# A change to a kernel

A Trainium2 kernel in Tile for eight cores. Each change is traced through the code before it is run; then its result is given, and at the end why.

## The inputs

From the reference program:

~~~python
D_MODEL = 2048
BATCH = 1
SEQ = 256
DEPTH = 2
GRID_W = 64
MIX_WIDTH = D_MODEL
DIFF_HEADS = 8
DIFF_QK_DIM = MIX_WIDTH // (4 * DIFF_HEADS)
DIFF_V_DIM = 2 * DIFF_QK_DIM
DIFF_W = DIFF_HEADS * DIFF_V_DIM
NA_HEADS = 8
NA_HEAD_DIM = MIX_WIDTH // (2 * NA_HEADS)
NA_W = NA_HEADS * NA_HEAD_DIM
NA_WIN_ROWS = 8
NA_WIN_COLS = 16
IN_COLS = 3 * DIFF_W + 3 * NA_W
D_FF = 4 * D_MODEL
ROPE_THETA = 10000.0
EPS = 1e-6
Q_BLOCK = 128
kernel_name = "hybrid_diffattn_natten_encoder"
_drawn_inputs = setup_float32
def setup_float32(seed: int = 0) -> dict:
    key = jax.random.key(0)
    ks = jax.random.split(key, 15)
    f32 = jnp.float32
    nrm = lambda k, shape, sc: jax.random.normal(k, shape, f32) * sc
    return {
        "x": nrm(ks[0], (BATCH, SEQ, D_MODEL), 1.0),
        "attn_norm": 1.0 + nrm(ks[1], (DEPTH, D_MODEL), 0.05),
        "w_in": nrm(ks[2], (DEPTH, D_MODEL, IN_COLS), D_MODEL ** -0.5),
        "lambda_q1": nrm(ks[3], (DEPTH, DIFF_QK_DIM), 0.1),
        "lambda_k1": nrm(ks[4], (DEPTH, DIFF_QK_DIM), 0.1),
        "lambda_q2": nrm(ks[5], (DEPTH, DIFF_QK_DIM), 0.1),
        "lambda_k2": nrm(ks[6], (DEPTH, DIFF_QK_DIM), 0.1),
        "diff_subln": 1.0 + nrm(ks[7], (DEPTH, DIFF_V_DIM), 0.05),
        "na_norm": 1.0 + nrm(ks[8], (DEPTH, NA_W), 0.05),
        "na_rpb": nrm(ks[9], (DEPTH, NA_HEADS, 2 * NA_WIN_ROWS - 1, 2 * NA_WIN_COLS - 1), 0.1),
        "w_out": nrm(ks[10], (DEPTH, MIX_WIDTH, D_MODEL), MIX_WIDTH ** -0.5),
        "mlp_norm": 1.0 + nrm(ks[11], (DEPTH, D_MODEL), 0.05),
        "w_mlp_in": nrm(ks[12], (DEPTH, D_MODEL, D_FF), D_MODEL ** -0.5),
        "w_mlp_out": nrm(ks[13], (DEPTH, D_FF, D_MODEL), D_FF ** -0.5),
        "final_norm": 1.0 + nrm(ks[14], (D_MODEL,), 0.05),
    }
def setup_float32(seed=0):
    import zlib
    import numpy as np
    out = dict(_drawn_inputs(seed))
    spreads = {}
    factors = {}
    for name, (base, spread) in spreads.items():
        noise = np.random.default_rng([zlib.crc32(name.encode()), seed]).standard_normal(out[name].shape)
        drawn = base * np.exp(spread * noise) if base else spread * noise
        out[name] = __import__('jax').numpy.asarray(drawn.astype(out[name].dtype))
    for name, factor in factors.items():
        out[name] = (out[name] * factor).astype(out[name].dtype)
    return out
def setup_inputs():
    return {k: jnp.asarray(v).astype(jnp.bfloat16) for k, v in setup_float32(0).items()}
~~~

## The kernel

This version passes the check below. Parts that the changes do not touch are left out, as marked.

~~~python
import math
import numpy as np
import ml_dtypes
import concourse.bass as bass
from concourse import mybir
BF = mybir.dt.bfloat16
F32 = mybir.dt.float32
Act = mybir.ActivationFunctionType
Alu = mybir.AluOpType
AX = mybir.AxisListType
GROUPS = [list(range(8))]
ALL = ("core_a", "core_b", "hbm")
PAIR = ("core_a", "core_b")
EPS = 1e-6
D = 2048
def input_shard_spec():
    return {
        "w_out": (None, None, ALL),
        "w_mlp_in": (None, None, ALL),
        "w_mlp_out": (None, ALL, None),
        "mlp_norm": (None, ALL),
        "final_norm": (ALL,),
        "na_norm": (None, PAIR),
        "na_rpb": (None, PAIR, None, None),
    }
def _tables():
# ... lines 27 to 50 left out
    win = np.tile(win, (2, 4)).astype(np.float32)
# ... lines 52 to 54 left out
    one = np.ones((128, 256), np.float32)
# ... lines 56 to 69 left out
def kernel(tc, ins, outs):
# ... lines 71 to 76 left out
    U16 = mybir.dt.uint16
# ... lines 78 to 84 left out
    ):
        def bank(tag, dt=F32):
            return psp.tile([128, 512 if dt == F32 else 1024], dt, name="bk" + tag, tag="bk" + tag)
        gates = {}
        def after(inst, gate):
            gates.setdefault(gate, []).append(inst)
        def sync_dep(inst, on, why):
            tc.add_manual_dep(
                inst.ins, on.ins.name,
                mybir.DependencyInfo(mybir.DependencyClass.Sync, mybir.DependencyReason.DATA),
                reason=why,
            )
        def open_gate(gate, inst):
            for g in gates.pop(gate, []):
                sync_dep(g, inst, gate)
        shr = cst.tile([128, 640], BF, name="shr")
        nc.scalar.dma_start(out=shr[:, 0:128], in_=shared_d[:, 0:128])
        ident, flip, perm = (shr[:, i * 128:i * 128 + 128] for i in range(3))
        sel_all, sel_na = shr[0:16, 384:512], shr[0:16, 512:640]
        vrow = cst.tile([28, 128], BF, name="vrow")
        nc.scalar.dma_start(out=vrow[0:16], in_=ins["attn_norm"][0].rearrange("(k p) -> k p", p=128))
        xin = [wk.tile([128, D], BF, name=f"xin{t}", tag="big", bufs=3) for t in range(2)]
        def load_x(t, half, queue):
            queue.dma_start(
                out=xin[t][:, half * 1024:half * 1024 + 1024],
                in_=ins["x"][0, t * 128:(t + 1) * 128, half * 1024:half * 1024 + 1024],
            )
# ... lines 112 to 115 left out
        pid_sp = nc.sync.partition_id()
        pid_gp = nc.gpsimd.partition_id()
        lams = cst.tile([8, 64], BF, name="lams")
        wdma = []
        def wload(out, in_, gate=None, depth=4):
            i = nc.sync.dma_start(out=out, in_=in_)
            if len(wdma) >= depth:
                sync_dep(i, wdma[-depth], "depth")
            if gate:
                after(i, gate)
            wdma.append(i)
        def load_layer(l):
            w = {}
# ... lines 129 to 131 left out
            for ch in range(2):
                tl = wp.tile([128, 8, 2, 256], BF, name=f"wqk{l}{ch}", tag="w")
                for kk in range(8):
# ... lines 135 to 137 left out
                    wload(tl[:, kk], src, depth=8)
                w["qk"].append(tl)
            if l == 0:
                nc.sync.dma_start(out=kc[:, 0:512], in_=kind_d[s_, :, 0:512].rearrange("s p c -> p (s c)"))
                nc.sync.dma_start(out=shr[:, 128:640], in_=shared_d[:, 128:640])
                nc.sync.dma_start(out=sm[:], in_=small_d[s_].rearrange("s p c -> p (s c)"))
            tl = wp.tile([128, 16, 256], BF, name=f"wv{l}", tag="w")
# ... lines 145 to 151 left out
            tl = wp.tile([128, 16, 256], BF, name=f"wout{l}", tag="w")
# ... lines 153 to 158 left out
            for ch in range(4):
                tl = wp.tile([128, 16, 256], BF, name=f"m1{l}{ch}", tag="w")
                for kk in range(0, 16, 4):
                    wload(tl[:, kk:kk + 4], src[:, kk:kk + 4, ch * 256:ch * 256 + 256],
                          {(0, 1, 4): "m0", (0, 2, 4): "x0", (1, 0, 0): "y11", (1, 0, 12): "n1"}.get((l, ch, kk)))
                w["m1"].append(tl)
            w["m2"] = []
            src = ins["w_mlp_out"][l].rearrange("(k p) c -> p k c", p=128)
            for ch in range(4):
                tl = wp.tile([128, 8, 512], BF, name=f"m2{l}{ch}", tag="w")
                for kk in range(0, 8, 2):
                    wload(tl[:, kk:kk + 2], src[:, kk:kk + 2, ch * 512:ch * 512 + 512],
                          f"x{l}" if l == 1 and ch == 0 and kk == 0 else None)
                w["m2"].append(tl)
            return w
        kc = cst.tile([128, 768], BF, name="kc")
        cos, sin, neg = (kc[:, i * 256:(i + 1) * 256] for i in range(3))
        sm = cst.tile([128, 8], F32, name="sm")
        fdiff, expn, fna = sm[:, 2:3], sm[:, 3:4], sm[:, 4:5]
        weights = [load_layer(0)]
        def load_late(gate):
            def late(out, in_):
                after(nc.gpsimd.dma_start(out=out, in_=in_), gate)
            late(
                out=vrow[16:18],
# ... lines 184 to 187 left out
            late(out=vrow[26:28], in_=ins["diff_subln"][:, :])
            late(
                out=xown[:],
                in_=ins["x"][0].rearrange("(t p) (r c) -> p t r c", p=128, c=256)[:, :, bass.ds(pid_gp, 1), :].rearrange("p t r c -> p t (r c)"),
            )
        onesb = cst.tile([128, 128], BF, name="onesb")
        nc.vector.memset(onesb[:], 1.0)
        onesf = cst.tile([128, 128], F32, name="onesf")
        nc.vector.memset(onesf[:], 1.0)
        epst = cst.tile([128, 1], F32, name="epst")
        nc.vector.memset(epst[:], EPS)
        identf = cst.tile([128, 128], F32, name="identf")
        gv0 = cst.tile([128, 16], F32, name="gv0")
        gv1 = cst.tile([128, 28], F32, name="gv1")
        WARM_T, WARM_W, WARM_M = 0, 0, 8
        def warm(p, n):
            for _ in range(n):
                nc.tensor.matmul(p[:, :128], onesb[:], onesb[:], start=True, stop=True)
        def spread_first():
            p = bank("b", BF)
            nc.tensor.transpose(p[:, 0:16], vrow[0:16], ident[0:16, 0:16])
            nc.vector.tensor_copy(gv0[:], p[:, 0:16])
        def spread_rest():
            p = bank("b", BF)
            nc.tensor.transpose(p[:, 0:28], vrow[:], ident[0:28, 0:28])
            nc.vector.tensor_copy(gv1[:], p[:, 0:28])
        def gvec(kind, l):
            o = {"attn": 14 + 2 * l, "mlp": 18 + 2 * l, "na": 22 + 2 * l}[kind]
            return gv1[:, o:o + 2]
        geff, lamv = [], []
        def layer_gains(l):
            linit = 0.8 - 0.6 * math.exp(-0.3 * l)
            g = cst.tile([128, 2], F32, name=f"geff{l}")
            s1 = wk.tile([128, 1], F32, name="s1")
            nc.vector.tensor_scalar(out=s1[:], in0=gv1[:, 26 + l:27 + l], scalar1=fdiff, scalar2=1.0 - linit, op0=Alu.mult, op1=Alu.mult)
            nc.vector.tensor_scalar(out=g[:], in0=gvec("na", l), scalar1=fna, scalar2=s1[:], op0=Alu.mult, op1=Alu.add)
            geff.append(g)
        lamex = {}
        def lambda_product():
            p = bank("b", BF)
            nc.tensor.transpose(p[0:64, 0:8], lams[:], ident[0:8, 0:8])
            lt = wk.tile([64, 2, 2, 2], BF, name="lamt", bufs=1)
            nc.vector.tensor_copy(lt[:], p[0:64, 0:8].rearrange("p (m s l) -> p m s l", m=2, s=2))
            pr = wk.tile([64, 2, 2], F32, name="lampr", bufs=1)
            nc.vector.tensor_tensor(pr[:], lt[:, :, 0], lt[:, :, 1], op=Alu.mult)
            lamex["pr"] = pr
        def lambda_exp():
            p = bank("b")
            nc.tensor.matmul(p[:, 0:4], onesf[0:64], lamex["pr"][:].rearrange("p m l -> p (m l)"), start=True, stop=True)
            ex = wk.tile([128, 2, 2], F32, name="lamex", bufs=1)
            nc.scalar.activation(ex[:], p[:, 0:4].rearrange("p (m l) -> p m l", m=2), Act.Exp)
            for l in range(2):
                lamex[l] = ex[:, :, l]
        def layer_lambda(l):
            linit = 0.8 - 0.6 * math.exp(-0.3 * l)
            ex = lamex[l]
            lv = cst.tile([128, 2], F32, name=f"lamv{l}")
            nc.vector.memset(lv[:, 0:1], 1.0)
            df = wk.tile([128, 1], F32, name="lamdf")
            nc.vector.tensor_sub(df[:], ex[:, 1:2], ex[:, 0:1])
            nc.vector.tensor_scalar(out=lv[:, 1:2], in0=df[:], scalar1=-linit, scalar2=fdiff, op0=Alu.add, op1=Alu.mult)
            lamv.append(lv)
        flipf = cst.tile([128, 128], BF, name="flipf")
        xres = [cst.tile([128, 2, 128], F32, name=f"xres{t}") for t in range(2)]
        def init_res(t):
            p = bank("b", BF)
            for j in range(2):
                nc.tensor.transpose(p[:, j * 128:j * 128 + 128], xown[:, t, j * 128:j * 128 + 128], ident)
            nc.vector.tensor_copy(xres[t][:], p[:, 0:256].rearrange("p (j c) -> p j c", j=2))
        rn = rx.tile([128, 2, 2, 8, 132], BF, name="rn")
        recv, bufs_ = {}, [rn[:]]
        for t in range(2):
            recv["n", t] = rn[:, t, :, :, 0:128]
            recv["f", t] = rn[:, t]
            for nm in "mxy":
                tl = rx.tile([128, 2, 8, 128], BF, name=f"r{nm}{t}")
                recv[nm, t] = tl[:]
                bufs_.append(tl[:])
            for nm in "MXN":
                tl = rx.tile([16, 128], BF, name=f"r{nm}{t}s")
                recv[nm, t] = tl[:]
                bufs_.append(tl[:])
        def sem_name(n):
            if n[:3] in (("y", 1, 0), ("n", 1, 0)):
                return n[:3]
            return n
        group = {}
        for l in range(2):
            for t in range(2):
                todo = [("m", l, t, 0), ("M", l, t), ("m", l, t, 1), ("X", l, t), ("N", l, t)]
                todo += [(nm, l, t, j) for nm in "xyn" for j in range(2)]
                if (l, t) == (1, 1):
                    todo.append(("y", l, t, 2))
                for n in todo:
                    if n[:2] != ("N", 1):
                        group.setdefault(sem_name(n), []).append(n)
        def kt(t, k):
            return recv["n", t][:, k % 2, k // 2]
        def x0(k, t=slice(None)):
            return recv["y", k // 8].rearrange("p j r c -> p (j r) c").rearrange("p (k t) c -> p k t c", t=2)[:, k % 8, t]
        KORD = list(range(0, 16, 2)) + list(range(1, 16, 2))
        with tc.collective(replica_groups=GROUPS, shared_outs=bufs_, sems=len(group)) as cc:
            sem = dict(zip(group, cc.sems))
            sent = {}
            rp = cst.tile([128, 2, 2, 6, 64], BF, name="rp")
            rpb = ins["na_rpb"]
            def load_rpb(l, gate=None):
                for h in range(2):
                    base = rpb[l, h]
                    for r in range(2):
                        src = bass.AP(base.tensor, base.offset + (5 - r) * 31 + 15 - 63, [[1, 64], [31, 6], [1, 64]])
                        i = nc.gpsimd.dma_start(out=rp[r * 64:r * 64 + 64, l, h], in_=src)
                        if gate:
                            after(i, gate)
            rpms = [cst.tile([128, 2, 256], BF, name=f"rpm{t}") for t in range(2)]
            rpm = {}
            def mask_rpb(l, t):
                rpm[l, t] = rpms[t]
                src = rp[:, l, :, 2 - 2 * t:6 - 2 * t].rearrange("p h a b -> p h (a b)")
                nc.gpsimd.tensor_scalar_mul(rpm[l, t][:], src, fna)
                nc.gpsimd.tensor_tensor(rpm[l, t][:], rpm[l, t][:], neg.unsqueeze(1).to_broadcast([128, 2, 256]), op=Alu.add)
            xown = cst.tile([128, 2, 256], BF, name="xown")
            gfin = cst.tile([128, 256], BF, name="gfin")
            def send(n, dst, src, **pattern):
                g = sem_name(n)
                inc = cc.remote_dma_broadcast_einops(dst, src, remote_sem=sem[g], **pattern)
                sent.setdefault(g, []).append((inc, dst))
                if len(sent[g]) == len(group[g]):
                    cc.wait_inc(sem[g], sum(i for i, _ in sent[g]), acquire=[d for _, d in sent[g]])
            def gather(n, dst, src):
                send(n, dst, src, repeat="R p f -> S p R f")
            def scatter(n, dst, src):
                send(n, dst, src, rearrange="R p S f -> S p R f")
            def row_sum(sqs):
                p = bank("b")
                for i, s in enumerate(sqs):
                    nc.tensor.matmul(p[0:64, 0:128], onesb[:, 0:64], s, start=i == 0, stop=i == len(sqs) - 1)
                return p
            def row_send(n, p):
                rw = wk.tile([64, 128], BF, name="rowp", bufs=3)
                nc.vector.tensor_copy(rw[:], p[0:64, 0:128])
                i = nc.vector.tensor_sub(rw[32:33], p[32:33, 0:128], rw[32:33])
                if n == ("N", 0, 1):
                    open_gate("n1", i)
                send(n, recv[n[0], n[2]], rw[0:64:32], repeat="R p f -> S (R p) f")
            def row_get(n, count, sel, column=False):
                src = recv[n[0], n[2]]
                p = bank("b")
                nc.tensor.matmul(p[:, 0:128], sel, src, start=True, stop=True)
                if column:
                    nc.tensor.matmul(p[:, 128:129], src, sel[:, 0:1], start=True, stop=True)
                w = 129 if column else 128
                ln = wk.tile([128, 129], F32, name="lnr")
                nc.scalar.activation(ln[:, :w], p[:, :w], Act.Ln, bias=epst[:], scale=1.0 / count)
                rb = wk.tile([128, 129], F32, name="rb", bufs=4)
                nc.scalar.activation(rb[:, :w], ln[:, :w], Act.Exp, scale=-0.5)
                return rb
            def first_tr(g, t):
                p = bank("b", BF)
                for k in range(4):
                    nc.tensor.transpose(p[:, k * 128:(k + 1) * 128], xin[t][:, (g * 4 + k) * 128:(g * 4 + k + 1) * 128], ident)
                return p
            def first_x(g, t, eng, p=None):
                p = p or first_tr(g, t)
                dst = recv["y", g // 2].rearrange("p j r c -> p (j r) c").rearrange("p (k t) c -> p k t c", t=2)[:, g % 2 * 4:g % 2 * 4 + 4, t]
                src = p[:, :512].rearrange("p (k c) -> p k c", k=4)
                if eng:
                    for k in range(4):
                        nc.scalar.activation(dst[:, k], src[:, k], Act.Copy, scale=gv0[:, g * 4 + k:g * 4 + k + 1])
                else:
                    gb = gv0[:, g * 4:g * 4 + 4].unsqueeze(2).to_broadcast([128, 4, 128])
                    nc.vector.tensor_tensor(dst, src, gb, op=Alu.mult)
            ss0 = wk.tile([128, 2, 2], F32, name="ss0", bufs=1)
            def first_squares(t, half):
                junk = wk.tile([128, D], BF, name="junk", tag="big", bufs=3)
                nc.scalar.activation(junk[:, 0:1024], xin[t][:, half * 1024:half * 1024 + 1024], Act.Square, accum_out=ss0[:, t, half:half + 1])
            def first_stat(t):
                ss = wk.tile([128, 1], F32, name="ssr")
                nc.vector.tensor_add(ss[:], ss0[:, t, 0:1], ss0[:, t, 1:2])
                ln = wk.tile([128, 1], F32, name="ln1")
                nc.scalar.activation(ln[:], ss[:], Act.Ln, bias=epst[:], scale=1.0 / D)
                rs = wk.tile([128, 1], F32, name=f"rs{t}", bufs=1)
                nc.scalar.activation(rs[:], ln[:], Act.Exp, scale=-0.5)
                return rs
            def first_diag(rs):
                dg = wk.tile([128, 128], F32, name="dg")
                nc.scalar.activation(dg[:], identf[:], Act.Copy, scale=rs[:])
                return dg
            def first_bcast(dgs):
                p = bank("b")
                for t in range(2):
                    nc.tensor.matmul(p[:, t * 128:t * 128 + 128], onesf[:], dgs[t][:], start=True, stop=True)
                return p
            def first_tables(p):
                both = wk.tile([128, 2, 256], BF, name="tball", bufs=1)
                rb = p[:, 0:256].unsqueeze(1).to_broadcast([128, 2, 256])
                nc.vector.tensor_tensor(both[:], rb, kc[:, 0:512].rearrange("p (s k) -> p s k", s=2), op=Alu.mult)
                return both
            def first_mix(raw, kr, qm, both, pk, pq):
                a = wk.tile([128, 3, 256], BF, name="ropea2", bufs=1)
                b = wk.tile([128, 3, 256], BF, name="ropeb2", bufs=1)
                qq = wk.tile([128, 2, 128], BF, name="qrope")
                tq = both[:, :, 0:128].unsqueeze(2).to_broadcast([128, 2, 2, 128])
                qa, qb = (o[:, 2].rearrange("p (i c) -> p i c", i=2) for o in (a, b))
                def ka(i):
                    nc.vector.tensor_tensor(a[:, i], raw[:, i], both[:, 0], op=Alu.mult)
                def kb(i):
                    nc.vector.tensor_tensor(b[:, i], pk[i][:, 0:256], both[:, 1], op=Alu.mult)
                def kadd(i):
                    nc.vector.tensor_add(kr[:, i], a[:, i], b[:, i])
# ... lines 398 to 408 left out
            def tables(t, rb):
                tb = wk.tile([128, 2, 128], BF, name=f"tb{t}", bufs=1)
                nc.vector.tensor_tensor(tb[:, 0], rb[:, :128], cos[:, t * 128:t * 128 + 128], op=Alu.mult)
                nc.vector.tensor_tensor(tb[:, 1], rb[:, :128], sin[:, t * 128:t * 128 + 128], op=Alu.mult)
                return tb
            def wslice(w, k, i):
                g, h = (1, i) if i < 2 else (0, i - 2)
                return w["qk"][k // 8][:, k % 8, g, h * 128:h * 128 + 128]
            def rope_perm(raw, t, i0):
                p = bank("b")
                nc.tensor.matmul(p[:, :256], perm, raw[:, i0:i0 + 2, t * 128:t * 128 + 128], start=True, stop=True)
                return p
            def rope_mix(raw, t, i0, tb, p, dst):
                src = raw[:, i0:i0 + 2, t * 128:t * 128 + 128]
                a = wk.tile([128, 2, 128], BF, name="ropea")
                b = wk.tile([128, 2, 128], BF, name="ropeb")
                nc.vector.tensor_tensor(a[:], src, tb[:, 0].unsqueeze(1).to_broadcast([128, 2, 128]), op=Alu.mult)
                nc.vector.tensor_tensor(b[:], p[:, :256].rearrange("p (i c) -> p i c", i=2), tb[:, 1].unsqueeze(1).to_broadcast([128, 2, 128]), op=Alu.mult)
                nc.vector.tensor_add(dst, a[:], b[:])
            def new_qkv():
                raw = wk.tile([128, 4, 256], BF, name="raw", bufs=1)
                kr = wk.tile([128, 2, 256], BF, name="kr", bufs=1)
                qm = wk.tile([128, 2, 2, 256], BF, name="qm", bufs=1)
                vs = [wk.tile([128, 256], BF, name=f"v{t}", tag=f"v{t}", bufs=1) for t in range(2)]
                return raw, kr, qm, vs
            def mix_k(q, t, tb, p):
                rope_mix(q[0], t, 0, tb, p, q[1][:, :, t * 128:t * 128 + 128])
            def mix_q(q, t, tb, p, defer=False):
                qq = wk.tile([128, 2, 128], BF, name="qrope")
                rope_mix(q[0], t, 2, tb, p, qq[:])
                nc.vector.tensor_scalar_mul(q[2][:, :, 0, t * 128:t * 128 + 128], qq[:], sm[:, 0:1])
                def second():
                    nc.scalar.activation(q[2][:, :, 1, t * 128:t * 128 + 128], qq[:], Act.Copy, scale=sm[:, 1:2])
                if defer:
                    return second
                second()
            def qk_mm(w, t, parts, first=False, halves=False):
                p = bank("a")
                if halves:
                    order = [(n, k) for o in range(2) for n in range(2) for k in KORD[o * 8:o * 8 + 8]]
                else:
                    order = [(n, k) for n in range(2) for k in KORD]
                steps = []
                for c, (n, k) in enumerate(order):
                    def f(n=n, k=k, c=c):
                        nc.tensor.matmul(p[:, n * 128:n * 128 + 128], wslice(w, k, parts[n]), x0(k, t) if first else kt(t, k), start=c == 0, stop=c == 31)
                    steps.append(f)
                return p, steps
            def qk_copy(p, raw, t, i0, n=2):
                nc.scalar.copy(raw[:, i0:i0 + n, t * 128:t * 128 + 128], p[:, :n * 128].rearrange("p (i c) -> p i c", i=n))
# ... lines 459 to 467 left out
                        def f(h=h, k=k, t=t):
                            ends = (0, 15) if first else (KORD[0], KORD[15])
                            nc.tensor.matmul(
                                p[h][:, t * 128:t * 128 + 128], x0(k, t) if first else kt(t, k), w["v"][:, k, h * 128:h * 128 + 128],
                                start=k == ends[0] and t == 0, stop=k == ends[1] and t == 1,
                            )
                        steps.append(f)
                return p, steps
            def make_v(pv, vs, rstd):
                def v_scale(h):
                    dst = slice(h * 128, h * 128 + 128)
                    for t in (0, 1) if h else (1, 0):
                        src = pv[h][:, t * 128:t * 128 + 128]
                        if t:
                            nc.vector.tensor_scalar_mul(vs[1][:, dst], src, rstd(1))
                        else:
                            nc.scalar.activation(vs[0][:, dst], src, Act.Copy, scale=rstd(0))
                return v_scale
            class Attention:
                def __init__(s, l, q):
                    s.l = l
                    s.raw, s.kr, s.qm, s.vs = q
                    s.st = {}
                def S(s, t, h):
                    p = bank("a")
                    d0 = 2 - 2 * t
                    if (s.l, t) == (0, 0):
                        nc.tensor.matmul(p[:, 0:256], flip, neg, start=True, stop=False)
                        nc.tensor.matmul(p[:, 0:256], flipf[:], rp[:, s.l, h, d0:d0 + 4].rearrange("p a b -> p (a b)"), start=False, stop=False)
                    else:
                        nc.tensor.matmul(p[:, 0:256], flip, rpm[s.l, t][:, h], start=True, stop=False)
                    nc.tensor.matmul(p[:, 0:256], s.qm[:, h, 0, t * 128:t * 128 + 128], s.kr[:, h], start=False, stop=True)
                    nc.tensor.matmul(p[:, 256:512], s.qm[:, h, 1, t * 128:t * 128 + 128], s.kr[:, h], start=True, stop=True)
                    s.st[t, h] = {"p": p}
                def mx(s, t, h):
                    d = s.st[t, h]
                    d["nmx"] = wk.tile([128, 2], F32, name="nmx", bufs=4)
                    nc.vector.tensor_reduce(d["nmx"][:], d["p"][:].rearrange("p (m k) -> p m k", m=2), axis=AX.X, op=Alu.max, negate=True)
                def ex(s, t, h):
                    d = s.st[t, h]
                    d["sums"] = wk.tile([128, 2], F32, name="sums", bufs=4)
                    d["pr"] = wk.tile([128, 2, 256], BF, name="pr", bufs=4)
                    for m in range(2):
                        nc.scalar.activation(d["pr"][:, m], d["p"][:, m * 256:m * 256 + 256], Act.Exp, bias=d["nmx"][:, m:m + 1], accum_out=d["sums"][:, m:m + 1])
                def cf(s, t, h):
                    d = s.st[t, h]
                    d["dg"] = wk.tile([128, 2, 128], BF, name="dgs")
                    cf = wk.tile([128, 2], F32, name="cf", bufs=4)
                    nc.vector.reciprocal(cf[:], d["sums"][:])
                    nc.vector.tensor_scalar_mul(d["dg"][:, 0], ident, cf[:, 0:1])
                    nc.vector.tensor_scalar(out=d["dg"][:, 1], in0=ident, scalar1=cf[:, 1:2], scalar2=lamv[s.l][:, 1:2], op0=Alu.mult, op1=Alu.mult)
                def start(s, t, h, n):
                    s.st[t, h]["pt"] = bank("b")
                    warm(s.st[t, h]["pt"], n)
                def T(s, t, h):
                    d = s.st[t, h]
                    if "pt" not in d:
                        s.start(t, h, 0)
                    for kb in range(2):
                        for m in range(2):
                            nc.tensor.matmul(d["pt"][:, kb * 128:kb * 128 + 128], d["pr"][:, m, kb * 128:kb * 128 + 128], d["dg"][:, m], start=m == 0, stop=m == 1)
                def wt(s, t, h):
                    d = s.st[t, h]
                    d["wT"] = wk.tile([128, 2, 128], BF, name="wT")
                    src = d["pt"][:, :256].rearrange("p (b q) -> p b q", b=2)
                    nc.scalar.copy(d["wT"][:], src) if h == 0 else nc.vector.tensor_copy(d["wT"][:], src)
                def PV(s, t, h):
                    d = s.st[t, h]
                    d["po"] = bank("b")
                    for kb in range(2):
                        nc.tensor.matmul(d["po"][:, :128], s.vs[kb][:, h * 128:h * 128 + 128], d["wT"][:, kb], start=kb == 0, stop=kb == 1)
                def sq(s, t, h):
                    d = s.st[t, h]
                    d["sq"] = wk.tile([128, 128], BF, name="osq", bufs=4)
                    nc.scalar.activation(d["sq"][:], d["po"][:, :128], Act.Square)
                def pb(s, t, h):
                    d = s.st[t, h]
                    d["pb"] = bank("b")
                    nc.tensor.matmul(d["pb"][:, :128], onesb[:], d["sq"][:], start=True, stop=True)
                def ln(s, t, h):
                    d = s.st[t, h]
                    ln = wk.tile([128, 128], F32, name="oln")
                    nc.scalar.activation(ln[:], d["pb"][:, :128], Act.Ln, bias=epst[:], scale=1.0 / 128)
                    d["ln"] = ln
                def er(s, t, h):
                    d = s.st[t, h]
                    d["rr"] = wk.tile([128, 128], F32, name="orr")
                    nc.scalar.activation(d["rr"][:], d["ln"][:], Act.Exp, scale=expn)
                def ou(s, t, h):
                    d = s.st[t, h]
                    pay = wk.tile([128, 128], BF, name="pay", bufs=6)
                    i = nc.vector.scalar_tensor_tensor(out=pay[:], in0=d["po"][:, :128], scalar=geff[s.l][:, h:h + 1], in1=d["rr"][:], op0=Alu.mult, op1=Alu.mult)
                    gather(("m", s.l, t, h), recv["m", t][:, h], pay[:])
                    if (t, h) == (0, 1):
                        open_gate(f"m{s.l}", i)
                def ro(s, t):
                    s.st[t] = row_sum([s.st[t, h]["sq"][:] for h in range(2)])
                def rs(s, t):
                    row_send(("M", s.l, t), s.st[t])
                def do(s, text, extra={}):
                    for tok in text.split():
                        if tok in extra:
                            extra[tok]()
                        else:
                            getattr(s, tok[:2].rstrip("0123456789"))(*[int(c) for c in tok if c.isdigit()])
            x_pay = {}
            class Project:
                def __init__(s, l, t, w):
                    s.l, s.t, s.w = l, t, w
                def start(s, n):
                    s.p = [bank("a") for _ in range(2)]
                    warm(s.p[0], n)
# ... lines 580 to 582 left out
                    def seed():
                        for j in range(2):
                            nc.tensor.matmul(s.p[j][:, 0:128], identf[:], xres[s.t][:, j], start=True, stop=False)
# ... lines 586 to 590 left out
                                def f(j=j, kind=kind, i=i):
                                    nc.tensor.matmul(
                                        s.p[j][:, kind * 128:kind * 128 + 128],
                                        s.w["out"][:, kind * 8 + 2 * i + h, j * 128:j * 128 + 128],
                                        mix[:, h, 2 * i + kind], start=s.t == 1 and (h, kind, i) == (0, 0, 0), stop=h == 1 and kind == 1 and i == 3,
                                    )
                                steps.append(f)
                    return steps
                def stat(s):
                    s.rb = row_get(("M", s.l, s.t), 1024, sel_na)
                def out(s, j):
                    u = wk.tile([128, 128], F32, name="xu")
# ... lines 603 to 606 left out
                    pay = wk.tile([128, 128], BF, name="pay", bufs=6)
# ... lines 608 to 615 left out
                def squares(s):
                    s.sq = []
                    for j in range(2):
                        sq = wk.tile([128, 128], BF, name="xsq", bufs=4)
                        nc.scalar.activation(sq[:], xres[s.t][:, j], Act.Square)
                        s.sq.append(sq)
                def row(s):
                    s.rp = row_sum([q[:] for q in s.sq])
                    row_send(("X", s.l, s.t), s.rp)
            class Mlp:
                def __init__(s, l, t, w):
                    s.l, s.t, s.w = l, t, w
                    s.x = recv["x", t]
                    s.uT = wk.tile([128, 8, 128], BF, name="uT")
                    s.ypay = wk.tile([128, 2, 8, 128], BF, name="ypay", tag="big", bufs=3)
                def stat(s):
                    s.rb = row_get(("X", s.l, s.t), D, sel_all)
                def start(s, n):
                    s.p = bank("a")
                    warm(s.p, n)
# ... lines 636 to 642 left out
                        def g(n=n, half=half, f=f, R=R):
                            if b and n == 0:
                                s.start(0)
                            ff = b * 4 + f
                            nc.tensor.matmul(
                                s.p[:, f * 128:f * 128 + 128],
                                s.w["m1"][ff // 2][:, 2 * R + half, (ff % 2) * 128:(ff % 2) * 128 + 128],
                                s.x[:, half, R], start=n == 0, stop=n == 63,
                            )
                        steps.append(g)
                    return steps
                def act(s, b):
                    ub = wk.tile([128, 4, 128], BF, name="ub")
                    nc.vector.scalar_tensor_tensor(
                        out=ub[:], in0=s.p[:].rearrange("p (f c) -> p f c", f=4), scalar=0.0,
                        in1=s.rb[:, 0:128].unsqueeze(1).to_broadcast([128, 4, 128]), op0=Alu.max, op1=Alu.mult,
                    )
                    nc.scalar.activation(s.uT[:, b * 4:b * 4 + 4], ub[:], Act.Square)
                def out_mm(s, p, where, f, start):
                    for at, size, S, j in where:
                        last = f == 7 and at == where[-1][0]
                        if s.l == 0:
                            nc.tensor.matmul(
                                p[:, at:at + 128], s.w["m2"][S // 2][:, f, (S % 2) * 256 + j * 128:(S % 2) * 256 + j * 128 + 128],
                                s.uT[:, f], start=start and at == 0, stop=last,
                            )
                        else:
                            rhs = s.w["m2"][S // 2][:, f].rearrange("p (r j c) -> p r j c", r=2, j=2)
                            cols = {512: lambda: rhs, 256: lambda: rhs[:, :, j], 128: lambda: rhs[:, :, 1, j * 64:j * 64 + 64]}[size]()
                            nc.tensor.matmul(p[:, at:at + size], s.uT[:, f], cols, start=start and at == 0, stop=last)
                def out(s, banks):
                    steps, ps = [], {}
                    for half in range(2):
                        for bi, where in enumerate(banks):
                            for f in range(half * 4, half * 4 + 4):
                                def g(bi=bi, where=where, f=f):
                                    if f == 0:
                                        ps[bi] = bank("a")
                                    s.out_mm(ps[bi], where, f, f == 0)
                                steps.append(g)
                    return ps, steps
                def out_quarters(s):
                    ps, steps = {}, []
                    for bi, (c, ranks) in enumerate(((0, (0, 2, 4, 6)), (1, (0, 2, 4)), (1, (6,)))):
                        where = [(i * 128, 128, S, c) for i, S in enumerate(ranks)]
                        part = []
                        for f in range(8):
                            def g(bi=bi, where=where, f=f):
                                if f == 0:
                                    ps[bi] = bank("a")
                                s.out_mm(ps[bi], where, f, f == 0)
                            part.append(g)
                        steps.append(part)
                    return ps, steps
                def copy_quarter(s, p, c, a, n, act):
                    src = p[:, :n * 64].rearrange("p (r c) -> p r c", r=n)
                    dst = s.ypay[:, 1, a:a + n, c * 64:c * 64 + 64]
                    return nc.scalar.copy(dst, src) if act else nc.vector.tensor_copy(dst, src)
                def exchange_quarter(s, c):
                    cols = slice(c * 64, c * 64 + 64)
                    scatter(("y", s.l, s.t, 1 + c), recv["y", s.t][:, 1, :, cols], s.ypay[:, 1, :, cols])
                def by_rank(s):
                    if s.l == 0:
                        return [[(i * 128, 128, 2 * ch + i // 2, i % 2) for i in range(4)] for ch in range(4)]
                    return [[(0, 512, 2 * ch, 0)] for ch in range(4)]
                def by_half(s, j):
                    sets = [(0, 4), (4, 2), (6, 2)] if j else [(0, 4), (4, 4)]
                    if s.l == 0:
                        return [[(i * 128, 128, a + i, j) for i in range(n)] for a, n in sets]
                    return [[(i * 256, 256, a + 2 * i, j) for i in range(n // 2)] for a, n in sets]
                def copy_rank(s, p, ch, act):
                    dst = s.ypay[:, :, 2 * ch:2 * ch + 2].rearrange("p j r c -> p r j c")
                    src = p[:].rearrange("p (r j c) -> p r j c", r=2, j=2)
                    return nc.scalar.copy(dst, src) if act else nc.vector.tensor_copy(dst, src)
                def copy_half(s, p, a, n, j, act):
                    src = p[:, :n * 128].rearrange("p (r c) -> p r c", r=n)
                    dst = s.ypay[:, j, a:a + n]
                    return nc.scalar.copy(dst, src) if act else nc.vector.tensor_copy(dst, src)
                def exchange(s, j):
                    scatter(("y", s.l, s.t, j), recv["y", s.t][:, j], s.ypay[:, j])
            class Reduce:
                def __init__(s, l, t):
                    s.l, s.t, s.p, s.sq = l, t, [None, None], []
                def split(s):
                    hl = wk.tile([128, 3, 256], BF, name="hl", tag="ropeb2" if s.t else "ropea2", bufs=1)
                    s.hl = hl[:, 0:2].rearrange("p s (j c) -> p s j c", j=2)
                    nc.vector.tensor_copy(s.hl[:, 0], xres[s.t][:])
                    nc.vector.tensor_sub(s.hl[:, 1], xres[s.t][:], s.hl[:, 0])
                def residual(s, p, j, last):
                    for i in range(2):
                        a, b = (ident, s.hl[:, i, j]) if s.l == 0 else (s.hl[:, i, j], ident)
                        nc.tensor.matmul(p, a, b, start=i == 0, stop=last and i == 1)
                def seed(s, j):
                    if s.l == 0:
                        s.p[j] = bank("b")
                        s.residual(s.p[j][:, 0:128], j, False)
                        return
                    for i in range(2):
                        s.p[i] = bank("b")
                        for h in range(2):
                            nc.tensor.matmul(s.p[i][:, 0:64], s.hl[:, h, j], ident[:, i * 64:i * 64 + 64], start=h == 0, stop=False)
                def add(s, j):
                    y = recv["y", s.t]
                    for r in range(8):
                        nc.tensor.matmul(s.p[j][:, 0:128], ident, y[:, j, r], start=False, stop=r == 7)
                def tree(s, *js):
                    y = recv["y", s.t]
                    n = len(js)
                    c = slice(js[0], js[0] + n)
                    a = wk.tile([128, 2, 4, 128], F32, name="ya", tag="ya", bufs=1)
                    nc.vector.tensor_tensor(a[:, 0:n], y[:, c, 0:4], y[:, c, 4:8], op=Alu.add)
                    nc.vector.tensor_tensor(a[:, 0:n, 0:2], a[:, 0:n, 0:2], a[:, 0:n, 2:4], op=Alu.add)
                    nc.vector.tensor_tensor(a[:, 0:n, 0], a[:, 0:n, 0], a[:, 0:n, 1], op=Alu.add)
                    if s.l == 0:
                        s.sum = xres[s.t]
                        nc.vector.tensor_tensor(s.sum[:, c], a[:, 0:n, 0], s.sum[:, c], op=Alu.add)
                    else:
                        s.sum = wk.tile([128, n, 128], F32, name=f"ysum{n}", tag="tball" if n == 2 else "ysum", bufs=1)
                        p = bank("b")
                        for j in js:
                            s.residual(p[:, j * 128:j * 128 + 128], j, True)
                        nc.vector.tensor_tensor(s.sum[:], a[:, 0:n, 0], p[:, 0:n * 128].rearrange("p (j c) -> p j c", j=n), op=Alu.add)
                def out(s, j):
                    p = s.p[j][:, 0:128] if s.l == 0 and s.p[j] else s.sum[:, j]
                    if s.l == 0:
                        pay = wk.tile([128, 128], BF, name="pay", bufs=6)
                        i = nc.scalar.activation(pay[:], p, Act.Copy, scale=gvec("attn", 1)[:, j:j + 1])
                        if s.t == 0:
                            open_gate(f"p{j}", i)
                        gather(("n", 0, s.t, j), recv["n", s.t][:, j], pay[:])
                        sq = wk.tile([128, 128], BF, name="xsq", bufs=4)
                        nc.scalar.activation(sq[:], p, Act.Square)
                        s.sq.append(sq)
                        if s.p[j]:
                            nc.vector.tensor_copy(xres[s.t][:, j], p)
                    else:
                        pay = wk.tile([128, 132], BF, name="payf", bufs=4)
                        nc.vector.memset(pay[:, 130:132], 0.0)
                        nc.vector.tensor_tensor(pay[:, 0:128], p, gfin[:, j * 128:j * 128 + 128], op=Alu.mult)
                        sq = wk.tile([128, 128], BF, name="xsq", bufs=4)
                        nc.scalar.activation(sq[:], p, Act.Square, accum_out=pay[:, 128:130].bitcast(F32))
                        gather(("n", 1, s.t, j), recv["f", s.t][:, j].bitcast(U16), pay[:].bitcast(U16))
                def last(s, i):
                    y = recv["y", s.t]
                    if i == 0:
                        s.pay = wk.tile([128, 132], BF, name="payf", bufs=4)
                    p = s.p[i][:, 0:64]
                    for r in range(8):
                        nc.tensor.matmul(p, ident, y[:, 1, r, i * 64:i * 64 + 64], start=False, stop=r == 7)
                    sq = wk.tile([128, 128], BF, name="xsq", bufs=4)
                    nc.scalar.activation(sq[:, 0:64], p, Act.Square, accum_out=s.pay[:, 128 + 2 * i:130 + 2 * i].bitcast(F32))
                    inst = nc.vector.tensor_tensor(s.pay[:, i * 64:i * 64 + 64], p, gfin[:, 128 + i * 64:192 + i * 64], op=Alu.mult)
                    if i:
                        gather(("n", 1, s.t, 1), recv["f", s.t][:, 1].bitcast(U16), s.pay[:].bitcast(U16))
                    return inst
                def row(s):
                    row_send(("N", 0, s.t), row_sum([q[:] for q in s.sq]))
            def run(steps, at={}):
                for i, f in enumerate(steps):
                    for g in at.get(i, []):
                        g()
                    f()
                for i in sorted(at):
                    if i >= len(steps):
                        for g in at[i]:
                            g()
            def final_stat(t):
                rv = recv["f", t]
                ss = wk.tile([128, 1], F32, name="ssr")
                nc.vector.reduce_sum(ss[:], rv.rearrange("p j r c -> p (j r) c")[:, :, 128:132].bitcast(F32), axis=AX.XY)
                ln = wk.tile([128, 1], F32, name="ln1")
                nc.scalar.activation(ln[:], ss[:], Act.Ln, bias=epst[:], scale=1.0 / D)
                rf = wk.tile([128, 1], F32, name="rsf")
                nc.scalar.activation(rf[:], ln[:], Act.Exp, scale=-0.5)
                return rf
            def final(t, rf):
                rv = recv["f", t]
                ot = wk.tile([128, 8, 256], BF, name="ot", tag="big", bufs=3)
                src = rv[:, :, :, 0:128].rearrange("p j r c -> p r j c")
                dst = ot[:].rearrange("p r (j c) -> p r j c", j=2)
                for q_, a, n in ((nc.sync, 0, 2), (nc.sync, 2, 2), (nc.scalar, 6, 2), (nc.sync, 4, 2)) if t else ((nc.sync, 0, 4), (nc.scalar, 6, 2), (nc.sync, 4, 2)):
                    if q_ is nc.scalar:
                        nc.scalar.activation(dst[:, a:a + n], src[:, a:a + n], Act.Copy, scale=rf[:])
                    else:
                        nc.vector.tensor_scalar_mul(dst[:, a:a + n], src[:, a:a + n], rf[:])
                    q_.dma_start(
                        out=out[0, t * 128:(t + 1) * 128, a * 256:(a + n) * 256],
                        in_=ot[:, a:a + n].rearrange("p r c -> p (r c)"),
                    )
            w = weights[0]
# ... lines 833 to 851 left out
            def k_cols(k):
                for i in range(2):
                    mm = nc.tensor.matmul(acc[i][:, :256], wslice(w, k, i), x0(k), start=k == 0, stop=k == 15)
                if k == 8:
                    open_gate("k8", mm)
            def q_cols(k):
                for i in range(2):
                    nc.tensor.matmul(acc[2][:, i * 128:i * 128 + 128], wslice(w, k, 2 + i), x0(k, 0), start=k == 0 and i == 0, stop=k == 15 and i == 1)
            after(nc.gpsimd.dma_start(out=kc[:, 512:768], in_=kind_d[bass.ds(pid_gp % 2, 1), :, 512:768].rearrange("s p c -> p (s c)")), "k8")
            load_rpb(0, "k8")
            load_late("k8")
# ... lines 863 to 887 left out
            nc.tensor.matmul(pk[1][:, 0:256], perm, raw[:, 1], start=True, stop=True)
            nc.scalar.activation(flipf[:], flip, Act.Copy, scale=fna)
            first_mix(raw, kr, qm, both, pk, pq)
            mask_rpb(0, 1)
# ... lines 892 to 896 left out
                def qn(n):
                    if not d:
                        d["p"], d["s"] = qk_mm(w, 1, (2, 3), first)
                    run(d["s"][:n])
                    d["s"] = d["s"][n:]
                def qc():
                    qn(32)
                    qk_copy(d["p"], q[0], 1, 2)
                def qm():
                    mix_q(q, 1, tb(), rope_perm(q[0], 1, 2))
                return qn, qc, qm
            def consts_late():
                spread_rest()
                layer_gains(0)
            late_q = make_late_q(w, q, lambda: tb[1], True)
            TAIL = "qc Wx qm Wy W1 X0 S10 mx10 ex10 S11 mx11 ex11 W2"
            ATT = (
# ... lines 914 to 925 left out
                def w0():
                    pj[0].start(0 if l else WARM_W)
                    run(first[:1])
                def wx():
                    run(first[1:9])
                    pj[0].stat()
                def wy():
                    run(first[9:])
                def w1():
                    run(pj[0].part(1))
                def x0_():
                    pj[0].out(0)
                    pj[0].out(1)
                    open_gate(f"x{l}", x_pay[l])
                    pj[0].squares()
                def w2():
                    pj[0].row()
                    ml[0].start(WARM_M)
# ... lines 944 to 966 left out
                def out_first(half, at={}):
                    ps, steps = ml[0].out(banks[half * 2:half * 2 + 2])
                    run(steps, at)
                    for b in range(2):
                        i = ml[0].copy_rank(ps[b], half * 2 + b, b)
                    return i
# ... lines 973 to 987 left out
                def sum_first():
                    if l:
                        rd[0].split()
                    rd[1].split()
                    for js in ((0, 1),) if l else ((0,), (1,)):
                        rd[0].tree(*js)
                        for j in js:
                            rd[0].out(j)
# ... lines 996 to 1001 left out
                def next_tables():
                    n0["rb"] = row_get(("N", 0, 0), D, sel_all, column=True)
# ... lines 1004 to 1037 left out
                    def next_tables1():
                        n1["rb"] = row_get(("N", 0, 1), D, sel_all, column=True)
# ... lines 1040 to 1076 left out
~~~

## The check

Each version is built for the chip and then run in the instruction-level simulator with its race detector on. The run must end, and the outputs must be finite and agree with the reference within bounds. A version can fail by a data race, a semaphore race, a deadlock, NaN or inf, wrong values, a read of memory that it has not written, or a refusal by the build. The simulator fills memory that was never written with NaN and refuses most reads of bytes that still belong to an earlier tile. Tile gives a tile its slot at its first write; tiles of one tag take their slots in the order in which the code first writes them, while other ready work may be reordered; a deadlock over slots is found when the kernel is built.

## Change 1, to the kernel above

~~~diff
--- before.py
+++ after.py
@@ -258,7 +258,7 @@
         recv, bufs_ = {}, [rn[:]]
         for t in range(2):
             recv["n", t] = rn[:, t, :, :, 0:128]
-            recv["f", t] = rn[:, t]
+            recv["f", t] = rn[:, t].rearrange("p j r c -> p (j r c)").rearrange("p (q r c) -> p q r c", q=2 + 2 * t, r=8)
             for nm in "mxy":
                 tl = rx.tile([128, 2, 8, 128], BF, name=f"r{nm}{t}")
                 recv[nm, t] = tl[:]
@@ -268,7 +268,7 @@
                 recv[nm, t] = tl[:]
                 bufs_.append(tl[:])
         def sem_name(n):
-            if n[:3] in (("y", 1, 0), ("n", 1, 0)):
+            if n[:3] in (("y", 1, 0), ("n", 1, 0), ("n", 1, 1)):
                 return n[:3]
             return n
         group = {}
@@ -277,7 +277,7 @@
                 todo = [("m", l, t, 0), ("M", l, t), ("m", l, t, 1), ("X", l, t), ("N", l, t)]
                 todo += [(nm, l, t, j) for nm in "xyn" for j in range(2)]
                 if (l, t) == (1, 1):
-                    todo.append(("y", l, t, 2))
+                    todo += [("y", l, t, 2), ("n", l, t, 2), ("n", l, t, 3)]
                 for n in todo:
                     if n[:2] != ("N", 1):
                         group.setdefault(sem_name(n), []).append(n)
@@ -778,10 +778,15 @@
                     else:
                         pay = wk.tile([128, 132], BF, name="payf", bufs=4)
                         nc.vector.memset(pay[:, 130:132], 0.0)
-                        nc.vector.tensor_tensor(pay[:, 0:128], p, gfin[:, j * 128:j * 128 + 128], op=Alu.mult)
+                        n = 1 + s.t
+                        c = 128 // n
+                        pc = pay[:].rearrange("p (q c) -> p q c", q=n)
+                        g = gfin[:, j * 128:j * 128 + 128]
+                        nc.vector.tensor_tensor(pc[:, :, 0:c], p.rearrange("p (q c) -> p q c", q=n), g.rearrange("p (q c) -> p q c", q=n), op=Alu.mult)
                         sq = wk.tile([128, 128], BF, name="xsq", bufs=4)
-                        nc.scalar.activation(sq[:], p, Act.Square, accum_out=pay[:, 128:130].bitcast(F32))
-                        gather(("n", 1, s.t, j), recv["f", s.t][:, j].bitcast(U16), pay[:].bitcast(U16))
+                        nc.scalar.activation(sq[:], p, Act.Square, scale=D ** -0.5, accum_out=pc[:, 0, c:c + 2].bitcast(F32))
+                        for i in range(n):
+                            gather(("n", 1, s.t, j * n + i), recv["f", s.t][:, j * n + i].bitcast(U16), pc[:, i, :c + (4 if n == 1 else 2)].bitcast(U16))
                 def last(s, i):
                     y = recv["y", s.t]
                     if i == 0:
@@ -790,10 +795,9 @@
                     for r in range(8):
                         nc.tensor.matmul(p, ident, y[:, 1, r, i * 64:i * 64 + 64], start=False, stop=r == 7)
                     sq = wk.tile([128, 128], BF, name="xsq", bufs=4)
-                    nc.scalar.activation(sq[:, 0:64], p, Act.Square, accum_out=s.pay[:, 128 + 2 * i:130 + 2 * i].bitcast(F32))
-                    inst = nc.vector.tensor_tensor(s.pay[:, i * 64:i * 64 + 64], p, gfin[:, 128 + i * 64:192 + i * 64], op=Alu.mult)
-                    if i:
-                        gather(("n", 1, s.t, 1), recv["f", s.t][:, 1].bitcast(U16), s.pay[:].bitcast(U16))
+                    nc.scalar.activation(sq[:, 0:64], p, Act.Square, scale=D ** -0.5, accum_out=s.pay[:, 66 * i + 64:66 * i + 66].bitcast(F32))
+                    inst = nc.vector.tensor_tensor(s.pay[:, i * 66:i * 66 + 64], p, gfin[:, 128 + i * 64:192 + i * 64], op=Alu.mult)
+                    gather(("n", 1, s.t, 2 + i), recv["f", s.t][:, 2 + i].bitcast(U16), s.pay[:, i * 66:i * 66 + 66].bitcast(U16))
                     return inst
                 def row(s):
                     row_send(("N", 0, s.t), row_sum([q[:] for q in s.sq]))
@@ -809,17 +813,16 @@
             def final_stat(t):
                 rv = recv["f", t]
                 ss = wk.tile([128, 1], F32, name="ssr")
-                nc.vector.reduce_sum(ss[:], rv.rearrange("p j r c -> p (j r) c")[:, :, 128:132].bitcast(F32), axis=AX.XY)
-                ln = wk.tile([128, 1], F32, name="ln1")
-                nc.scalar.activation(ln[:], ss[:], Act.Ln, bias=epst[:], scale=1.0 / D)
+                c = 64 if t else 128
+                nc.vector.reduce_sum(ss[:], rv.rearrange("p q r c -> p (q r) c")[:, :, c:].bitcast(F32), axis=AX.XY)
                 rf = wk.tile([128, 1], F32, name="rsf")
-                nc.scalar.activation(rf[:], ln[:], Act.Exp, scale=-0.5)
+                nc.gpsimd.tensor_scalar(rf[:], ss[:], EPS, -0.5, op0=Alu.add, op1=Alu.pow)
                 return rf
             def final(t, rf):
                 rv = recv["f", t]
                 ot = wk.tile([128, 8, 256], BF, name="ot", tag="big", bufs=3)
-                src = rv[:, :, :, 0:128].rearrange("p j r c -> p r j c")
-                dst = ot[:].rearrange("p r (j c) -> p r j c", j=2)
+                src = rv[:, :, :, 0:64 if t else 128].rearrange("p q r c -> p r q c")
+                dst = ot[:].rearrange("p r (q c) -> p r q c", q=4 if t else 2)
                 for q_, a, n in ((nc.sync, 0, 2), (nc.sync, 2, 2), (nc.scalar, 6, 2), (nc.sync, 4, 2)) if t else ((nc.sync, 0, 4), (nc.scalar, 6, 2), (nc.sync, 4, 2)):
                     if q_ is nc.scalar:
                         nc.scalar.activation(dst[:, a:a + n], src[:, a:a + n], Act.Copy, scale=rf[:])
~~~

### Trace

1. The hunks, in order.
- `recv["f", t]`: new view of `rn[:, t]`, split into `q=2 + 2 * t` blocks of 8 ranks.
- `sem_name`: `("n", 1, 1)` becomes a grouped key, so its sends share one semaphore.
- `todo`: for (1, 1) the names `("n", 1, 1, 2)` and `("n", 1, 1, 3)` are added.
- `Reduce.out`, layer 1: the `payf` tile is viewed as `pc` with `n = 1 + s.t` pieces, `Square` gets `scale=D ** -0.5`, and there are n gathers per call.
- `Reduce.last`: the statistic moves to `66 * i + 64`, the data to `i * 66`, and every i is gathered.
- `final_stat`: the slice of statistics changes, and Ln and Exp become one GpSimd add and pow.
- `final`: `src` and `dst` take 4 pieces of 64 for t=1.

2. View sizes. `rn` is `[128, 2, 2, 8, 132]`, so `rn[:, t]` holds 2·8·132 = 2112 contiguous elements per partition. For t=0, q=2 and r=8 give c=132, the old shape. For t=1, q=4 and r=8 give c = 2112/32 = 66. Block q of t=1 starts at 528q, so q=0,1 fill elements 0 to 1055, exactly the old j=0 region, and q=2,3 fill the old j=1 region. Nothing crosses into t=0, and the merge `(j r c)` is legal because the strides are 1056, 132 and 1.

3. Does the new layout overwrite layer-0 data that is still needed? `recv["n", 1]` aliases the same bytes and is read by `kt` in the layer-1 projections. The layer-1 gathers of t=1 start only after `tree` or `last` has consumed the `y` pieces of all eight cores. Each core's `y` follows its own layer-1 attention, whose scores need those projections. The old j=0 and j=1 writes occupied the same union of bytes at the same points. The arrivals therefore stay behind every core's reads by data dependence.

4. Semaphore counts. For (1, 1) the list now has n names 0 and 1 from `for j in range(2)`, plus 2 and 3: four members under key `("n", 1, 1)`. For (1, 0) the key still has two.
Sends for t=1: `out(0)` has n=2 and sends `j * n + i` = 0, 1; `last(0)` sends 2; `last(1)` sends 3. On the fourth, `len(sent[g]) == len(group[g])` holds, and `cc.wait_inc` takes the sum of the four increments and acquires all four destinations.
The callers lie in left-out lines 1004–1037 and 1040–1076. The printed parts agree with them: `exchange_quarter` supplies y members 1 and 2, and `last(i)` consumes `y[:, 1, r, i * 64:...]`. If the j=1 half went through `out(1)` instead, the names would again be 2 and 3.

5. Can the shared semaphore be met by the wrong increments? The wait is for the full total of the four broadcasts, not for an intermediate value. The Trainium skill's page on DMA warns that an intermediate value does not tell which bytes have landed when transfers share a semaphore; only the full count is used here. No other name maps to the key, because `("n", 0, ...)` differs in its second entry and `("N", ...)` in its first. One semaphore fewer is allocated, by `sems=len(group)`. The earlier separate wait for the j=0 part is gone; does anything read that part before the common wait? Its printed readers are `final_stat(1)` and `final(1)`, which need all four pieces anyway.

6. `out` at t=0. n=1, c=128, `pc` is `[128, 1, 132]`. The product writes elements 0:128, the accumulator writes 128:130 as one fp32, and the memset covers 130:132. The slice `:c + 4` is all 132. The destination `recv["f", 0][:, j]` is `[128, 8, 132]`. All the sent bytes are written.

7. `out` at t=1, j=0. n=2, c=64, `pc` is `[128, 2, 66]`. The product writes elements 0:64 and 66:130. The accumulator writes `pc[:, 0, 64:66]`, elements 64:66 at byte 128, a multiple of 4. The memset's 130:132 is `pc[:, 1, 64:66]`, so the second piece carries a zero statistic. `:c + 2` is 66. Both pieces are wholly written before their gathers. The operand `p` is `s.sum[:, 0]`, an fp32 `[128, 128]`; its rearrangement gives `[128, 2, 64]`, matching `g` and the output.

8. `last`. For i=0 the data goes to 0:64 and the statistic to 64:66; for i=1, 66:130 and 130:132. Each gather sends `i * 66:i * 66 + 66`, all written by that call. Does `last(1)` write bytes that the first gather is still reading? 66:132 does not meet 0:66. Byte 260 for the second statistic is aligned to 4.
Slots: `payf` has `bufs=4`, with two uses for t=0, one for `out(0)` and one for `last`. Four slots cover all four without reuse.

9. The statistic's values. ACTIVATE applies the scale before the function, as the Trainium skill says on ScalarE, so `Square` with `D ** -0.5` accumulates sum(x²)/2048. Both `out` and `last` use it, so all parts carry the same normalisation. `sq` itself is not read in these layer-1 branches. For t=0, `c:` takes four bf16 elements, two fp32 per block, with the second zero. For t=1 it takes two, one fp32 per block: the full j=0 sum, zero, and the two halves of j=1. The total over 8 ranks is the mean of squares, and `(ss + EPS) ** -0.5` equals the former Exp of −0.5·Ln(ss/D + EPS).

10. The bitcast in `reduce_sum`. For t=1 the view is `[128, 32, 66]`, sliced at 64 and bitcast to `[128, 32, 1]` fp32, with row step 33 words and offset 32 words. `rn[:, 1]` begins 2112 elements in, an even number, so alignment holds. q and r merge because 8·66 = 528. `AX.XY` reduces both dims into `ss[:, 0:1]`, which is fp32, so no low-precision accumulation arises.

11. The GpSimd instruction. Input and output are SBUF tiles from `wk`, so the ban on PSUM for GpSimd is not touched. A tensor-scalar form already runs on this engine in `mask_rpb`, through `tensor_scalar_mul`. The Trainium skill does not say whether pow is available there; that remains unconfirmed. The argument is positive, since it is a mean of squares plus 1e-6, so no NaN comes from the power. The producer of `ss` is VectorE and the consumers of `rf` are ScalarE and VectorE; these are ordinary tile dependencies that Tile turns into waits.
Could the instruction block a send in a cycle? The one for t=0 needs only the t=0 gathers of all cores, which precede its reduction and need no result of `final_stat`. The t=1 one follows every t=1 send. No cycle is visible.

12. `final`. For t=1, `src` becomes `[128, 8, 4, 64]` and `dst` is `ot` seen as `[128, 8, 4, 64]`. Rank r occupies columns 256r, and block q columns 64q within it. Blocks 0 and 1 hold j=0 with `gfin[:, 0:128]`; blocks 2 and 3 hold j=1 with `gfin` from 128 + 64i. The column order agrees with the DMA's `(r c)`. For t=0, q=2 and c=128 reproduce the old copy.

13. Weighing. Counts, byte ranges, alignment and output columns all agree. The riskiest new access is the read of t=1 as four 66-element blocks; it is closed by the four-member group and by `acquire=[d for _, d in sent[g]]`. The residual doubts are pow on GpSimd and the left-out call sites. The forecast is a pass.

Verdict before the run: it passes the check (chance of passing: 82 in 100).

### Result

The version was refused by the build.

~~~text
AssertionError: tensor_scalar on nc.gpsimd: op0=add and op1=pow must each be one of bypass, add, subtract, mult, max, min, is_equal, is_gt, is_ge, is_le, is_lt, the Pool engine's TENSOR_SCALAR op set (neuron-cc: NCC_IXCG966 "Instruction engine check failed (Pool)"; a bit-vector op pair is a Vector-engine-only form there, NCC_IBIR766). not_equal and the bit-vector ops run on nc.vector.tensor_scalar; divide, pow, mod and abs_max on neither engine's tensor_scalar
~~~

## Trying a fix

Step 11 left pow unconfirmed. The message's op1=pow is final_stat's `op1=Alu.pow` in `nc.gpsimd.tensor_scalar`, outside the Pool op set; VectorE's tensor_scalar lacks it too. The repair must supply (ss + EPS) ** -0.5 without dividing again by D. ScalarE's Ln and Exp can do so. No other printed line uses pow.

~~~diff
--- before.py
+++ after.py
@@ -817,5 +817,7 @@
                 nc.vector.reduce_sum(ss[:], rv.rearrange("p q r c -> p (q r) c")[:, :, c:].bitcast(F32), axis=AX.XY)
                 rf = wk.tile([128, 1], F32, name="rsf")
-                nc.gpsimd.tensor_scalar(rf[:], ss[:], EPS, -0.5, op0=Alu.add, op1=Alu.pow)
+                ln = wk.tile([128, 1], F32, name="ln1")
+                nc.scalar.activation(ln[:], ss[:], Act.Ln, bias=epst[:], scale=1.0)
+                nc.scalar.activation(rf[:], ln[:], Act.Exp, scale=-0.5)
                 return rf
             def final(t, rf):
~~~

The refused instruction is gone. `Square` already divides by D through its scale, so Ln takes scale 1.0, and Exp yields the same reciprocal root as before the change. The `ln1` tile and both functions existed before, so no space is added. What remains is the change's own risk: the refusal may have hidden a fault in the four-part exchange, its shared semaphore or the left-out callers. The printed counts and byte ranges agree, so a pass is likely. Chance of passing: 85 in 100.

The patched version passed the check.

The run confirms that the patched version builds and passes, with Ln and Exp at scale 1.0 on the already normalised sum; it was not run on a chip. For the check the patch cures the fault and adds no ordering. It gives up the move of the reciprocal root in `final_stat` to one GpSimd instruction, while the four-piece exchange and the scaled squares stay. No printed line shows another place to mend.

## Why change 1 failed

The build allows a GpSimd `tensor_scalar` only when each of its two ops is in the engine's listed set; one allowed op does not carry the other. The rule comes from the builder's assertion and is tested before any value exists, so the positive argument of the power could not help. Before the change, `final_stat` took the root through ScalarE's `Act.Ln` and `Act.Exp`, and this rule never applied to it.

On a chip. The build refuses this version, so no program exists and nothing reaches a chip.

The trace in hindsight. Step 11 went wrong. It took comfort from "A tensor-scalar form already runs on this engine in `mask_rpb`, through `tensor_scalar_mul`", and left pow "unconfirmed". That precedent shows only a multiply. An engine that accepts an instruction form need not accept every ALU op in it, so the pair `op0=Alu.add, op1=Alu.pow` needed its own check.

In the printed lines of the failing version `Alu.pow` occurs only in the added instruction, and the printed GpSimd arithmetic of the starting kernel uses multiply and add, both in `mask_rpb`. The printed code could raise the doubt, but knowledge of the builder's rule was needed to close it. Step 13 listed the doubt, ranked it as residual and named the block view as the riskiest access.

The view sizes of step 2, the four-member group of step 4 and the byte ranges of steps 6 to 8 hold on a recount, and the patched version passed with those lines unchanged. One detail of step 3 is false: the t=1 writes are not all made "at the same points" as before, because `last(0)` now sends its piece at once, where the old code sent the whole j=1 half in `last(1)`. The conclusion of step 3 stands, since that piece still depends on the `y` data of all eight cores.

To carry over. When a change moves arithmetic to GpSimd `tensor_scalar`, check both `op0` and `op1` against that engine's op set; the same form with a multiply proves nothing for `pow`.
